# A change to a kernel

A Trainium2 kernel in Tile. Each change is traced through the code before it is run; then its result is given, and at the end why.

## The inputs

From the reference program:

~~~python
D_MODEL = 1024
BATCH = 1
SEQ = 512
DEPTH = 2
HEAD_DIM = 64
ROT_DIM = HEAD_DIM // 4
ROPE_THETA = 500000.0
NORM_EPS = 1e-6
D_FF = 2816
MOBA_HEADS = 8
MOBA_BLOCK = 256
MOBA_TOPK = 3
MOBA_Q_CHUNK = 64
MOBA_WIDTH = MOBA_HEADS * HEAD_DIM
GMLP_GROUPS = 8
GMLP_GROUP_DIM = 64
GMLP_CHUNK = 128
GMLP_WIDTH = GMLP_GROUPS * GMLP_GROUP_DIM
EVEN_IN = 3 * MOBA_WIDTH + 2 * GMLP_WIDTH
EVEN_OUT = MOBA_WIDTH + GMLP_WIDTH
DIFF_HEADS = 8
DIFF_QK_DIM = HEAD_DIM
DIFF_V_DIM = 2 * HEAD_DIM
DIFF_QK_WIDTH = DIFF_HEADS * 2 * DIFF_QK_DIM
DIFF_WIDTH = DIFF_HEADS * DIFF_V_DIM
ODD_IN = 2 * DIFF_QK_WIDTH + DIFF_WIDTH
DIFF_Q_BLOCK = 128
N_EVEN = (DEPTH + 1) // 2
N_ODD = DEPTH // 2
kernel_name = 'hybrid_moba_gmlp_diffattn_macaron'
_gather_blocks = jax.vmap(jax.vmap(lambda tab, idx: tab[idx]))
_drawn_inputs = setup_inputs
def setup_inputs(seed: int = 0) -> dict:
    key = jax.random.key(seed)
    ks = iter(jax.random.split(key, 32))
    nrm = lambda shape, scale: jax.random.normal(next(ks), shape, jnp.float32) * scale
    gain = lambda shape: 1.0 + nrm(shape, 0.02)
    return {
        'x': nrm((BATCH, SEQ, D_MODEL), 1.0),
        'ffn_pre_norm': gain((DEPTH, D_MODEL)),
        'ffn_pre_w_gate': nrm((DEPTH, D_MODEL, D_FF), D_MODEL ** -0.5),
        'ffn_pre_w_up': nrm((DEPTH, D_MODEL, D_FF), D_MODEL ** -0.5),
        'ffn_pre_w_down': nrm((DEPTH, D_FF, D_MODEL), D_FF ** -0.5),
        'mix_norm': gain((DEPTH, D_MODEL)),
        'ffn_post_norm': gain((DEPTH, D_MODEL)),
        'ffn_post_w_gate': nrm((DEPTH, D_MODEL, D_FF), D_MODEL ** -0.5),
        'ffn_post_w_up': nrm((DEPTH, D_MODEL, D_FF), D_MODEL ** -0.5),
        'ffn_post_w_down': nrm((DEPTH, D_FF, D_MODEL), D_FF ** -0.5),
        'even_w_in': nrm((N_EVEN, D_MODEL, EVEN_IN), D_MODEL ** -0.5),
        'even_w_out': nrm((N_EVEN, EVEN_OUT, D_MODEL), EVEN_OUT ** -0.5),
        'gmlp_ln_g': gain((N_EVEN, GMLP_GROUPS, GMLP_GROUP_DIM)),
        'gmlp_ln_b': nrm((N_EVEN, GMLP_GROUPS, GMLP_GROUP_DIM), 0.02),
        'gmlp_w_s': nrm((N_EVEN, GMLP_GROUPS, GMLP_CHUNK, GMLP_CHUNK), GMLP_CHUNK ** -0.5),
        'gmlp_b_s': 1.0 + nrm((N_EVEN, GMLP_GROUPS, GMLP_CHUNK), 0.02),
        'odd_w_in': nrm((N_ODD, D_MODEL, ODD_IN), D_MODEL ** -0.5),
        'odd_w_out': nrm((N_ODD, DIFF_WIDTH, D_MODEL), DIFF_WIDTH ** -0.5),
        'diff_lambda_q1': nrm((N_ODD, DIFF_QK_DIM), 0.1),
        'diff_lambda_k1': nrm((N_ODD, DIFF_QK_DIM), 0.1),
        'diff_lambda_q2': nrm((N_ODD, DIFF_QK_DIM), 0.1),
        'diff_lambda_k2': nrm((N_ODD, DIFF_QK_DIM), 0.1),
        'diff_subln_g': gain((N_ODD, DIFF_V_DIM)),
        'final_norm': gain((D_MODEL,)),
    }
def setup_inputs(seed=0):
    import zlib
    import numpy as np
    out = dict(_drawn_inputs(seed))
    spreads = {}
    factors = {'ffn_pre_norm': 4.38,
     'mix_norm': 2.799,
     'ffn_post_norm': 5.684,
     'gmlp_ln_g': 21.991,
     'gmlp_ln_b': 22.312,
     'gmlp_b_s': 6.495,
     'diff_lambda_q2': 2.931,
     'diff_subln_g': 56.296,
     'final_norm': 8.488}
    for name, (base, spread) in spreads.items():
        noise = np.random.default_rng([zlib.crc32(name.encode()), seed]).standard_normal(out[name].shape)
        drawn = base * np.exp(spread * noise) if base else spread * noise
        out[name] = __import__('jax').numpy.asarray(drawn.astype(out[name].dtype))
    for name, factor in factors.items():
        out[name] = (out[name] * factor).astype(out[name].dtype)
    return out
~~~

## The kernel

This version passes the check below. Parts that the changes do not touch are left out, as marked.

~~~python
import math
from contextlib import ExitStack
import numpy as np
import concourse.bass as bass
import concourse.tile as tile
from concourse import mybir
from concourse.masks import make_identity
from concourse._compat import with_exitstack
F32 = mybir.dt.float32
F32R = mybir.dt.float32r
I32 = mybir.dt.int32
AF = mybir.ActivationFunctionType
OP = mybir.AluOpType
AX = mybir.AxisListType
P = 128
T = 512
D = 1024
KT = D // P
TT = T // P
FF = 2816
NF = FF // P
HF = NF // 2
EPS = 1e-6
BIG = 3.0e38
LAMBDA_INIT = 0.8 - 0.6 * math.exp(-0.3 * 1)
@with_exitstack
def trunk_kernel(ctx: ExitStack, tc: tile.TileContext, a, out):
    nc = tc.nc
    const = ctx.enter_context(tc.tile_pool(name="const", bufs=1))
    act = ctx.enter_context(tc.tile_pool(name="act", bufs=1))
    sm = ctx.enter_context(tc.tile_pool(name="sm", bufs=2))
    ps = ctx.enter_context(tc.tile_pool(name="ps", bufs=8, space=bass.MemoryType.PSUM))
    def bank(name):
        return ps.tile([P, 512], F32, name=name, tag="bank")
    BUFS = {"r2": 28, "h": 19, "tmp": 7, "row": 4}
    def t2k(tag, name, dt=F32):
        return act.tile([P, T], dt, name=name, tag=tag, bufs=BUFS[tag])
    def tmp(name, dt=F32):
        return t2k("tmp", name, dt)
    def w4(name, dt=F32):
        return act.tile([P, 2, T], dt, name=name, tag="w4", bufs=14)
    EB = 3
    EV = (2, 4, 5)
    EV0 = (5, 9, 10)
    OD = (3, 4, 6, 7, 9, 10)
    class Item:
        def __init__(self, loads, raw, pre=None, frees=1, free_pre=0, ahead=0, post=None):
            self.loads, self.raw, self.pre, self.frees, self.free_pre = loads, raw, pre, frees, free_pre
            self.ahead, self.post = ahead, post
    class Stream:
        def __init__(self):
            self.slots, self.items, self.pend = [], [], {}
            self.tokens, self.need, self.loaded, self.live = [], [], 0, 0
            self.pres, self.halves, self.cur, self.mids = 0, [], 0, []
            self.raws = 2
            self.rounded, self.moved = [], []
            self.behind = None
        def item(self, it):
            self.items.append(it)
            if not it.loads:
                self.need.append(len(self.tokens))
                return
            at = len(self.tokens) - it.ahead
            self.tokens[at:at] = it.loads
            self.need = [n + len(it.loads) if n > at else n for n in self.need]
            self.need.append(max(self.need[-1:] + [at + len(it.loads)]))
        def add(self, items, fn, dense=False, raws=2, ahead=3):
            first = len(self.items)
            for it in items:
                self.item(it)
            self.slots.append((first, len(self.items), fn, dense, raws, ahead))
        def later(self, n, fn, front=False):
            fns = self.pend.setdefault(self.cur + n, [])
            fns.insert(0 if front else len(fns), fn)
        def load(self, must, may):
            must = self.need[min(must, len(self.items)) - 1] if must else 0
            may = self.need[min(may, len(self.items)) - 1]
            while self.loaded < must or (self.loaded < may and self.live < self.raws):
                self.moved.append(self.tokens[self.loaded]())
                self.loaded += 1
                self.live += 1
        def pre_to(self, n):
            while self.pres < min(n, len(self.items)):
                it = self.items[self.pres]
                self.load(self.pres + 1, self.pres + 1)
                self.pres += 1
                if it.pre:
                    it.pre()
                self.live -= it.free_pre
        def split_to(self, n):
            while len(self.halves) < min(n, len(self.items)):
                i = len(self.halves)
                self.pre_to(i + 1)
                it = self.items[i]
                raw = it.raw()
                hi, lo = w4("w_hi", F32R), w4("w_lo", F32R)
                hi, lo = [t.rearrange("p n t -> p (n t)")[:, :raw.shape[1]] for t in (hi, lo)]
                self.rounded.append(nc.scalar.activation(hi, raw, AF.Copy))
                if self.behind is None:
                    nc.vector.tensor_sub(lo, raw, hi.bitcast(F32))
                else:
                    with tc.issue_after(self.behind.ins):
                        nc.vector.tensor_sub(lo, raw, hi.bitcast(F32))
                    self.behind = None
                self.live -= it.frees
# ... lines 106 to 108 left out
        def run(self):
            for i, (first, end, fn, dense, raws, ahead) in enumerate(self.slots):
                self.raws = raws
                if dense:
# ... lines 113 to 126 left out
        def step(self):
            self.cur += 1
            mids, self.mids = self.mids, []
            for aux in self.pend.pop(self.cur, []) + mids:
                aux()
        def drain(self):
            while self.pend or self.mids:
                self.step()
    st = Stream()
    def chunk(*srcs, mixed=None):
        keep = {}
        def load():
            t = w4("w_raw").rearrange("p n t -> p (n t)")
            o = 0
            if mixed:
                v = t.rearrange("p (e q c) -> p e q c", q=2, c=mixed)
                for q, s in enumerate(srcs):
                    done = nc.sync.dma_start(v[:, :, q], s.rearrange("p (e c) -> p e c", c=mixed))
                keep["raw"] = t
                return done
            for s in srcs:
                done = nc.sync.dma_start(t[:, o:o + s.shape[1]], s)
                o += s.shape[1]
            keep["raw"] = t[:, :o]
            return done
        return Item([load], lambda: keep["raw"])
    def mm3(o, sh, sl, mh, ml, first, last):
        nc.tensor.matmul(o, sh, mh, start=first, stop=False)
        nc.tensor.matmul(o, sh, ml, start=False, stop=False)
        nc.tensor.matmul(o, sl, mh, start=False, stop=last)
    gains = const.tile([P, 7, KT], F32, name="gains")
    nc.scalar.dma_start(gains, a["gains"])
    xs = act.tile([P, KT, T], F32, name="x")
# ... lines 160 to 162 left out
    nc.sync.dma_start(x[0], a["xT"][0])
    for q, s in enumerate(cuts):
        for c in range(2):
            (nc.sync if q + c else nc.scalar).dma_start(first_raws[c][:, s], a["gu0"][0, c][:, s])
# ... lines 167 to 175 left out
    neg_gains = const.tile([P, 7, KT], F32, name="neg_gains")
    nc.vector.tensor_scalar(neg_gains, gains, -1.0, None, op0=OP.mult)
    ident = const.tile([P, P], F32, name="ident")
    make_identity(nc, ident)
    eps1 = const.tile([P, 1], F32, name="eps1")
    nc.vector.memset(eps1, EPS)
    ones1 = const.tile([P, 1], F32, name="ones1")
    nc.vector.memset(ones1, 1.0)
    def rsqrt(dst, src, scale, n, plus=EPS):
        v, y, a, b = [sm.tile([P, n], F32, name=f"rs{i}") if n <= 32 else tmp(f"rs{i}") for i in range(4)]
# ... lines 186 to 196 left out
    class Norm:
        def __init__(self, idx):
            self.idx = idx
            self.hi, self.lo = {}, {}
            self.acc = self.row = None
        def gain(self, k):
            return gains[:, self.idx, k:k + 1]
        def split(self, k):
            g = self.gain(k)
            hi, lo = t2k("r2", "xh", F32R), t2k("r2", "xl", F32R)
            nc.scalar.activation(hi, x[k], AF.Copy, scale=g)
            self.rest_of = nc.vector.scalar_tensor_tensor(lo, x[k], g, hi.bitcast(F32), op0=OP.mult, op1=OP.subtract)
            self.hi[k], self.lo[k] = hi, lo
        def square(self, k):
            new = self.acc is None
            if new:
                self.acc = t2k("row", "acc")
            sq = self.acc if new else tmp("sq")
            nc.scalar.activation(sq, x[k], AF.Square)
            if not new:
                nc.vector.tensor_add(self.acc, self.acc, sq)
        def feed(self, k):
            self.split(k)
            self.square(k)
        def sums(self):
            pc = bank("pc")
            for t in range(TT):
                nc.tensor.matmul(pc[:, t:t + 1], self.acc[:, t * P:(t + 1) * P], ones1, start=True, stop=True)
            self.col = sm.tile([P, TT], F32, name="rcol", bufs=2)
            self.root = rsqrt(self.col, pc[:, :TT], 1.0 / D, TT)
        def spread(self):
            self.row = bcast_row(self.col, "R")
        def finish_soon(self, wait=1, gap=1):
            self.ready = st.cur + wait + gap
            st.later(wait, self.sums)
            st.later(wait + gap, self.spread)
    LO, HI = slice(0, 256), slice(256, 512)
    KLO, KHI = (0, 1, 2, 3), (4, 5, 6, 7)
    ORDER = (0, 4, 1, 5, 2, 6, 3, 7)
    class SevenNorm(Norm):
        def __init__(self, idx):
            super().__init__(idx)
            self.xt, self.rest = {}, {}
        def halves(self, t, src):
            nc.scalar.activation(t[:, 0], src, AF.Copy)
            nc.vector.tensor_sub(t[:, 1], src, t[:, 0].bitcast(F32))
        def whole(self, p):
            k, q = KLO[p], KHI[p]
            for c, i, s in ((1, k, LO), (2, q, LO), (3, q, HI)):
                self.xt[c, p] = (self.hi[i][:, s], self.lo[i][:, s])
# ... lines 247 to 268 left out
        def last_sums(self):
            for p in range(4):
                k = KLO[p]
                t = (self.hi[k][:, HI], self.lo[k][:, HI])
                nc.scalar.activation(t[0], self.rest[p], AF.Copy)
                nc.vector.tensor_sub(t[1], self.rest[p], t[0].bitcast(F32))
                self.xt[4, p] = t
    def bcast_row(col, name, keep_psum=False):
        pr = bank("pr")
        for t in range(TT):
            nc.tensor.transpose(pr[:, t * P:(t + 1) * P], col[:, t:t + 1].to_broadcast([P, P]), ident)
        if keep_psum:
            return pr
        row = t2k("row", name)
        nc.scalar.activation(row, pr, AF.Copy)
        return row
    def split(src, name, tag):
        return split_into(t2k(tag, name + "h", F32R), t2k(tag, name + "l", F32R), src)
    def split_into(hi, lo, src):
        nc.scalar.activation(hi, src, AF.Copy)
        nc.vector.tensor_sub(lo, src, hi.bitcast(F32))
        return hi, lo
    def project(b, w, norm, ks=range(KT)):
        for k in ks:
            s = slice(k * P, (k + 1) * P)
            mm3(b, w[0][:, s], w[1][:, s], norm.hi[k], norm.lo[k], k == 0, k == KT - 1)
    BANK = {1: "A", 6: "A", 7: "A", 4: "A", 2: "B", 5: "D", 3: "D"}
    class Seven:
        def __init__(self, n, order):
            self.n, self.order = n, order
            self.raw, self.bank = {}, {}
        def load(self, name, *quarters):
            def go():
                t = self.raw[name] = w4("w_raw").rearrange("p n t -> p (n t)")[:, :2 * self.n * P]
                for i, q in enumerate(quarters):
                    dst, src = self.source(t, *q)
                    if i == 0:
                        nc.sync.dma_start(dst, src)
                    else:
                        nc.gpsimd.dma_start(dst, src, accum_op=OP.add)
            return go
        def item(self, c):
            r = self.raw
            def raw(n):
                return lambda: r[n]
            def add(dst, other):
                return lambda: nc.vector.tensor_add(r[dst], r[dst], r[other])
            if c == 1:
                return Item([self.load("a11", (0, 0))], raw("a11"), frees=0)
            if c == 2:
                known = self.order > 1
                return Item([] if known else [self.load("a12", (0, 1))], raw("a12"), frees=int(known or self.order == 0))
            if c == 3:
                if self.order == 0:
                    return Item([], raw("z"))
                known = self.order == 1
                return Item([] if known else [self.load("a12", (0, 1))], raw("z"), add("z", "a12"), free_pre=int(known))
            if c == 4:
                return Item([self.load("a22", (1, 1))], raw("a22"))
            if c == 5:
                return Item([self.load("z", (1, 0), (1, 1))], raw("z"), frees=0, ahead=1)
            if c == 6:
                def post():
                    dst, s = self.source(r["z"], 0, 1)
                    nc.gpsimd.dma_start(dst, s, accum_op=OP.add)
                return Item([], raw("z"), add("z", "a11"), frees=0, free_pre=1, post=post if self.order == 0 else None)
            return Item([self.load("c", (0, 0), (1, 0))], raw("c"), ahead=1)
        def slot(self, c):
            name, new = BANK[c], c in (1, 2, 5)
            def fn(w):
                if new:
                    self.bank[name] = bank("p" + name)
                b = self.bank[name]
                go = {"skip_group_check": True}
                for p in range(self.n):
                    t = self.moving(c, p)
                    for j in range(2):
                        o = b[:, j * 256:(j + 1) * 256]
                        s = slice((j * self.n + p) * P, (j * self.n + p + 1) * P)
                        nc.tensor.matmul(o, w[0][:, s], t[0], start=new and p + j == 0, stop=False, **go)
                        nc.tensor.matmul(o, w[0][:, s], t[1], start=False, stop=False, **go)
                        nc.tensor.matmul(o, w[1][:, s], t[0], start=False, stop=p == self.n - 1, **go)
                for n, aux in self.after(c):
                    st.later(n, aux, c == 6)
            return fn
        def add(self, c, raws=7):
            st.add([self.item(c)], self.slot(c), dense=True, raws=raws)
    def pair(ap):
        return ap.rearrange("p (g t) -> p g t", g=2)
    PARTS = ((0, 3), (3, 6), (6, 9), (9, HF))
    def ffn(which, norm, feed):
        gu, wd = a[f"gu{which}"], a[f"wd{which}"]
        plain = 1 if which else 2
        H, G = {}, {}
        spare = {}
        def gu_tile():
            return act.tile([P, 2, T], F32, name="gu", tag="e", bufs=3)
        def h_tile(c=None):
            if c not in (2, 4):
                return t2k("h", "h", F32R)
            if c == 2:
                spare["t"] = w4("h", F32R)
            return spare["t"][:, (2, 4).index(c)]
        def seven(s):
            return s < PARTS[-1][0]
        def product_of(f, s=slice(0, T)):
            g = G[f]
            nc.vector.tensor_mul(g[:, 1, s], g[:, 1, s], g[:, 0, s])
        def last(s):
            return any(s == e - 1 for _, e in PARTS)
        def parts(hi, lo, src):
            nc.scalar.activation(hi, src, AF.Copy)
            nc.vector.tensor_sub(lo, src, hi.bitcast(F32))
        def operand(s, c, src):
            t = h_tile(c if last(s) else None).rearrange("p (n t) -> p n t", n=2)
            parts(t[:, 0], t[:, 1], src)
            H[c, s] = (t[:, 0], t[:, 1])
        def operands(s, cs, src):
            hi, lo = h_tile(), h_tile()
            parts(hi, lo, src)
            for c, t in zip(cs, (LO, HI)):
                H[c, s] = (hi[:, t], lo[:, t])
        def whole_split(f):
            H[f] = split(G[f][:, 1], "h", "h")
        def quarter(s, m, half):
            return G[s + m * HF][:, 1, half]
        sums = {}
        def sums_57(s):
            t = tmp("h57")
            nc.vector.tensor_sub(t[:, LO], quarter(s, 0, LO), quarter(s, 0, HI))
            nc.vector.tensor_sub(t[:, HI], quarter(s, 1, HI), quarter(s, 0, HI))
            operands(s, (5, 7), t)
            sums[s] = t
        def sum_6(s):
            t = tmp("h64")
            nc.vector.scalar_tensor_tensor(t[:, LO], quarter(s, 0, LO), -1.0, sums[s][:, HI],
                                           op0=OP.mult, op1=OP.subtract)
            sums[s] = t
        def sum_4(s):
            t = sums[s]
            nc.vector.scalar_tensor_tensor(t[:, HI], quarter(s, 1, LO), -1.0, t[:, LO],
                                           op0=OP.mult, op1=OP.subtract)
        def first_operands(s):
            operand(s, 1, quarter(s, 0, LO))
            sums_57(s)
        def other_operands(s):
            operands(s, (2, 3), G[s + HF][:, 1])
            sum_6(s)
            sum_4(s)
            operands(s, (6, 4), sums[s])
        def behind_tap(s):
            if which and s == plain:
                with tc.issue_after(steps[s + 1].tap.ins):
                    other_operands(s)
            else:
                other_operands(s)
        class Up(Seven):
            def __init__(self, s):
                super().__init__(4, int(last(s)))
                self.s, self.seven = s, seven(s)
                self.late = last(s) and seven(s)
                self.v = {}
            def source(self, t, m, half):
                return (t.rearrange("p (g c) -> p g c", g=2),
                        gu[self.s + m * HF].rearrange("g p c -> p g c")[:, :, half * T:(half + 1) * T])
            def moving(self, c, p):
                return norm.xt[c, p]
            def after(self, c):
                s = self.s
                if c in (1, 6):
                    return [(1, lambda: self.copied(c))]
                if c == 2:
                    return [(1, self.c11)]
                if c == 7:
                    return [(1, self.c22)]
                if c == 3:
                    if self.late:
                        return [(1, self.c12), (2, lambda: sums_57(s)), (3, self.sixth)]
                    if last(s):
                        return [(1, self.c12), (2, lambda: product_of(s)), (2, lambda: whole_split(s))]
                    return [(1, self.c12), (2, lambda: product_of(s))] + (
                        [(2, lambda: first_operands(s)), (3, lambda: behind_tap(s))] if self.seven
                        else [(3, lambda: whole_split(s))])
                if c == 4:
                    if self.late:
                        return [(1, self.c21), (2, lambda: product_of(s + HF, LO)), (3, self.second),
                                (4, lambda: operand(s, 4, sums[s][:, HI]))]
                    if last(s):
                        return [(1, self.c21), (1, lambda: product_of(s + HF)), (1, lambda: whole_split(s + HF))]
                    return [(1, self.c21), (2, lambda: product_of(s + HF))] + (
                        [] if self.seven else [(3, lambda: whole_split(s + HF))])
                return []
            def copied(self, c):
                v = tmp("v")
                self.tap = nc.scalar.activation(v, self.bank["A"], AF.Copy, scale=-1.0 if c == 7 else 1.0)
                self.v[c] = pair(v)
            def row(self, s):
                return norm.row[:, None, s].to_broadcast([P, 2, s.stop - s.start])
            def c11(self):
                g = G[self.s] = gu_tile()
                nc.vector.tensor_add(g[:, :, LO], self.v[1], pair(self.bank["B"]))
                if self.late:
                    nc.vector.tensor_mul(g[:, :, LO], g[:, :, LO], self.row(LO))
                    self.quarter_done(0, LO)
                    st.later(1, lambda: operand(self.s, 1, quarter(self.s, 0, LO)))
            def quarter_done(self, m, s):
                g = G[self.s + m * HF]
                nc.scalar.activation(g[:, 0, s], g[:, 0, s], AF.Silu)
                product_of(self.s + m * HF, s)
            def c22(self):
                self.copied(7)
                t = G[self.s + HF] = gu_tile()
                g = t[:, :, HI]
                nc.vector.tensor_sub(g, self.v[7], pair(self.bank["D"]))
                nc.vector.tensor_mul(g, g, self.row(HI))
                if self.late:
                    self.quarter_done(1, HI)
                    st.later(1, lambda: operand(self.s, 3, quarter(self.s, 1, HI)))
            def c12(self):
                g = G[self.s]
                nc.vector.tensor_add(g[:, :, HI], self.v[6], pair(self.bank["D"]))
                if self.late:
                    nc.vector.tensor_mul(g[:, :, HI], g[:, :, HI], self.row(HI))
                    self.quarter_done(0, HI)
                else:
                    nc.vector.tensor_mul(g, g, norm.row[:, None].to_broadcast([P, 2, T]))
                    nc.scalar.activation(g[:, 0], g[:, 0], AF.Silu)
            def c21(self):
                g = G[self.s + HF]
                nc.vector.scalar_tensor_tensor(g[:, :, LO], pair(self.bank["A"]), -1.0,
                                               self.row(LO), op0=OP.mult, op1=OP.mult)
                s = LO if self.late else slice(0, T)
                nc.scalar.activation(g[:, 0, s], g[:, 0, s], AF.Silu)
            def sixth(self):
                sum_6(self.s)
                operand(self.s, 6, sums[self.s][:, LO])
            def second(self):
                operand(self.s, 2, quarter(self.s, 1, LO))
                sum_4(self.s)
        class Down(Seven):
            def __init__(self, d, s0, s1):
                super().__init__(s1 - s0, 2)
                self.d, self.s0, self.cols = d, s0, slice(s0 * P, s1 * P)
            def source(self, t, m, half):
                d = self.d + 2 * m
                return (t.rearrange("p (d c) -> p d c", d=2),
                        wd[half, d:d + 2].rearrange("d p c -> p d c")[:, :, self.cols])
            def moving(self, c, p):
                return H[c, self.s0 + p]
            def after(self, c):
                m, half, sign = {1: (0, LO, 1), 2: (0, LO, 1), 5: (1, HI, -1), 6: (0, HI, 1),
                                 7: (1, HI, -1), 3: (0, HI, 1), 4: (1, LO, -1)}[c]
                def go():
                    o = xs[:, self.d + 2 * m:self.d + 2 * m + 2, half]
                    nc.vector.scalar_tensor_tensor(o, pair(self.bank[BANK[c]]), 0.5 * sign, o,
                                                   op0=OP.mult, op1=OP.add)
                return [(1, go)]
        def down(ds, s0, s1):
            n = s1 - s0
            late = (s1 - 1, s1 - 1 + HF)
            def fn(*ws):
                py = {}
                order = [s for s in range(s0, s1)] + [s + HF for s in range(s0, s1)]
                runs = [order] if len(ds) == 1 else [[f for f in order if f not in late], list(late)]
                for r, fs in enumerate(runs):
                    for d, w in zip(ds, ws):
                        if r == 0:
                            py[d] = bank("py")
                        for f in fs:
                            i = (f - s0) if f < HF else n + f - HF - s0
                            s = slice(i * P, (i + 1) * P)
                            mm3(py[d], w[0][:, s], w[1][:, s], *H[f], r == 0 and f == fs[0],
                                r == len(runs) - 1 and f == fs[-1])
                        if r == len(runs) - 1:
                            nc.vector.scalar_tensor_tensor(x[d], py[d], 0.5, x[d], op0=OP.mult, op1=OP.add)
                            feed(d)
                            if which == 2 and d == ORDER[-1]:
                                st.behind = norms[4].rest_of
            return fn
        def down_halves(ds, s0, s1, root):
            n = s1 - s0
            order = [s for s in range(s0, s1)] + [s + HF for s in range(s0, s1)]
            def fn(*ws):
# ... lines 552 to 554 left out
                for t in (LO, HI):
                    for j, d in enumerate(ds):
                        w = ws[j // 2]
                        for f in order:
# ... lines 559 to 562 left out
                            nc.tensor.matmul(py[d][:, t], w[0][:, s], hi[:, t],
                                             start=t == LO and f == order[0], stop=False, **go)
                            nc.tensor.matmul(py[d][:, t], w[0][:, s], lo[:, t], start=False, stop=False, **go)
                            nc.tensor.matmul(py[d][:, t], w[1][:, s], hi[:, t], start=False,
# ... lines 567 to 571 left out
        def product(f, pg, pu):
            t = G[f] = gu_tile()
            g, u = t[:, 0], t[:, 1]
            nc.vector.tensor_mul(g, pg, norm.row)
            nc.scalar.activation(g, g, AF.Silu)
            nc.vector.tensor_mul(u, pu, norm.row)
            nc.vector.tensor_mul(u, u, g)
            if f >= HF:
                st.later(1, lambda: first_operands(f - HF))
                st.later(2, lambda: other_operands(f - HF))
        banks = {}
        def x_sums(p):
            if which > 0:
                return norm.sums_for(p)
            with tc.issue_after((st.rounded[p // 2 + 1] if p < 3 else norm.root).ins):
                norm.sums_for(p)
        def squares(n):
            with tc.issue_after(st.rounded[n].ins):
                for k in range(4 * n, 4 * n + 4):
                    norm.square(k)
        def first(wg, wu):
            if which == 0:
                squares(0)
                st.later(1, lambda: squares(1))
                norm.finish_soon(4, 1)
            else:
# ... lines 598 to 612 left out
            for p in range(4):
                norm.whole(p)
            st.later(wait, lambda: product(0, pg, pu))
            for p in range(4):
                st.later(p + (2 if which == 0 and p == 3 else 1), lambda p=p: x_sums(p))
        def gate(f):
            def fn(w):
                banks[f] = bank("pg")
                project(banks[f], w, norm)
            return fn
        def up(f):
            def fn(w):
                b = bank("pu")
                project(b, w, norm)
                st.later(max(1, norm.ready - st.cur), lambda: product(f, banks[f], b))
                if f == HF + plain - 1:
                    st.later(4 if which else 2, norm.last_sums)
            return fn
        def add(items, fn, raws=7, dense=1, ahead=3):
            st.add(items, fn, dense=dense, raws=raws, ahead=ahead)
# ... lines 633 to 643 left out
        for s0, s1 in PARTS:
            for s in range(max(s0, plain), s1):
                for c in (5, 6, 2, 7, 1, 3, 4) if last(s) else (5, 6, 2, 7, 1, 4, 3):
                    if c == 1:
                        if s + 1 < HF and (s == plain or s > s0):
                            steps[s + 1].add(1)
                    elif c == 2 and which and s == plain:
                        continue
                    elif s == plain or s > s0 or c in (3, 4):
# ... lines 653 to 660 left out
            if which < 3:
                for ds in [ORDER[:2]] + [(d,) for d in ORDER[2:]]:
                    add([chunk(wd[0, d][:, cols], wd[1, d][:, cols]) for d in ds], down(ds, s0, s1), 5,
                        ahead=2 if which == 2 and ds == ORDER[-1:] else 3)
                continue
            add([chunk(wd[0, d][:, cols], wd[1, d][:, cols]) for d in ORDER[:2]], down(ORDER[:2], s0, s1), 5)
            add([chunk(*[wd[m, d][:, cols] for d in ORDER[i:i + 2] for m in range(2)]) for i in (2, 4, 6)],
                down_halves(ORDER[2:], s0, s1, lambda g: nc.scalar.activation(warm1[:1], g, AF.Sqrt, scale=0.0, bias=eps1[:1])), 5)
    def out_proj(w, halves, hi, lo, norm):
        py = {}
        def mul(d, ws, ks):
            for k in ks:
                s = slice(((d % 2) * 4 + k % 4) * P, ((d % 2) * 4 + k % 4 + 1) * P)
                mm3(py[d], ws[0][:, s], ws[1][:, s], hi[k], lo[k],
                    k == halves[0][0], k == halves[1][-1])
        def done(d):
            nc.vector.tensor_add(x[d], py[d], x[d])
            norm.split(d)
            if d < 4:
                st.later(2, lambda: norm.square(d))
            else:
                norm.square(d)
        def begin(p):
            def fn(ws):
                for d in (2 * p, 2 * p + 1):
                    py[d] = bank("py")
                    mul(d, ws, halves[0])
            return fn
        def end(p):
            def fn(ws):
                for d in (2 * p, 2 * p + 1):
                    mul(d, ws, halves[1])
                    done(d)
            return fn
        def end_early(wa, wb):
            done_ks = {d: [] for d in range(4)}
            for k in halves[1]:
                for d in range(4):
                    if k in hi:
                        mul(d, (wa, wb)[d // 2], [k])
                        done_ks[d].append(k)
                st.step()
            st.drain()
            for d in range(4):
                mul(d, (wa, wb)[d // 2], [k for k in halves[1] if k not in done_ks[d]])
                done(d)
        st.add([chunk(w[0, 0])], begin(0))
# ... lines 708 to 710 left out
        st.add([chunk(w[2, 1])], end(2), raws=4)
        st.add([chunk(w[3, 0])], begin(3), raws=4)
        st.add([chunk(w[3, 1])], end(3), raws=5)
    mask = const.tile([P, 512], F32, name="mask")
# ... lines 715 to 717 left out
    SWAP = list(range(8, 16)) + list(range(8)) + list(range(16, 32))
    def rope_tables(norm):
        both = []
        for n in range(2):
            t = t2k("row", "rope")
            nc.sync.dma_start(t, a["rope"][:, n])
            nc.gpsimd.tensor_mul(t, t, norm.row)
            both.append(t)
        return both
    HALF = (slice(0, 64), slice(64, P))
    def two(name, dt=F32):
        return w4(name, dt)
    def rotated(pq, tables, place, at_once=False):
        cr, sr = tables
        sw, q = tmp("sw"), tmp("q")
        nc.vector.stream_shuffle(sw, pq, SWAP)
        nc.vector.tensor_mul(q, pq, cr)
        nc.vector.tensor_mul(sw, sw, sr)
        nc.vector.tensor_add(q, q, sw)
        if at_once:
            place(q)
        else:
            st.mids.append(lambda: place(q))
    class Pair:
        def __init__(self):
            self.QS, self.KH, self.KL = [], [], []
        def q(self, q):
            for h in range(2):
                own, other = HALF[h], HALF[1 - h]
                t = t2k("r2", "qs", F32R)
                nc.scalar.activation(t[own], q[own], AF.Copy)
                nc.vector.tensor_sub(t[other], q[own], t[own].bitcast(F32))
                self.QS.append(t)
        def k(self, k):
# ... lines 752 to 755 left out
            def move():
                with tc.issue_after(st.moved[-1].ins):
                    nc.sync.dma_start(u[a].bitcast(F32), t[b].bitcast(F32))
                    nc.sync.dma_start(u[b].bitcast(F32), t[b].bitcast(F32))
                nc.gpsimd.dma_start(t[b].bitcast(F32), t[a].bitcast(F32))
            st.later(1, move)
            for w in (t, u):
                self.KH.append(w[:, 0])
                self.KL.append(w[:, 1])
        def scores(self, c, su, o, ebufs):
            nm = sm.tile([P, TT], F32, name="nm")
# ... lines 767 to 780 left out
            all_e = act.tile([P, 10 * P], F32, name="e", tag="e", bufs=ebufs)
# ... lines 782 to 819 left out
    def attend_tokens(v, pt):
        o = bank("o")
        for j in range(TT):
            for i in range(j, TT):
                s = slice(i * P, (i + 1) * P)
                nc.tensor.matmul(o[:, s], pt[j][:, (i - j) * P:(i - j + 1) * P], v[j], start=i == 0,
                                 stop=i == j, skip_group_check=True)
        return o
    def project_tokens(w, norm, begin, evac):
# ... lines 829 to 844 left out
        for c in range(4):
            st.add([chunk(w[c])], part(c))
    def qk_slots(w, norm, tables, pair, hold, after, soon=False):
        def fn(o):
            def go(ws):
                b = bank("pq")
                project(b, ws, norm)
                def evac():
                    rotated(b, tables(), pair.k if o == 0 else pair.q, o == 0 and soon)
                    if o == 1 and hold:
                        st.later(1, after)
                    elif o == 1:
                        after()
                if hold:
                    st.later(hold - o, evac)
                else:
                    evac()
# ... lines 862 to 864 left out
    def even_mixer(norm, then):
# ... lines 866 to 869 left out
        s2 = sm.tile([P, TT, 8], F32, name="ln_s2", bufs=1)
        rs = sm.tile([P, TT, 8], F32, name="ln_rs", bufs=1)
        def begin():
            norm.finish_soon(2)
            st.later(4, lambda: box.update(rope=rope_tables(norm)))
            for c in range(2):
                ws = tmp("ws")
# ... lines 877 to 883 left out
            ln = sm.tile([P, 2, 4], F32, name="ln", bufs=1)
# ... lines 885 to 887 left out
            bs = act.tile([P, T], F32, name="bs", tag="e", bufs=EB)
# ... lines 889 to 892 left out
            def biases():
                for c in range(2):
                    b = bank("prow")
                    nc.tensor.matmul(b, one, wsh[c], start=True, stop=False)
                    nc.tensor.matmul(b, one, wsl[c], start=False, stop=True)
                    for i in range(4):
                        m, r = 2 * c + i // 2, slice(i % 2 * 64, i % 2 * 64 + 64)
                        nc.vector.scalar_tensor_tensor(bs[r, m], b[r, i * P:(i + 1) * P], ln[r, 1, m:m + 1],
                                                       bs[r, m], op0=OP.mult, op1=OP.add)
            st.later(4, biases)
        def by_group(g):
            return g.rearrange("p (g d) -> p g d", d=64)
        def evac_gate(b):
            gv = [two("gv") for _ in range(2)]
            for t in range(TT):
                g = gv[t // 2][:, t % 2]
                nc.scalar.activation(g, b[t], AF.Gelu_apprx_tanh, scale=norm.col[:, t:t + 1])
                cen[t] = g
            for t in range(TT):
                st.later(1 + t // 2, lambda t=t: center(t))
                st.later(4 + t // 2, lambda t=t: finish_gate(t))
            st.later(3, lambda: rsqrt(rs.rearrange("p t g -> p (t g)"), s2.rearrange("p t g -> p (t g)"),
                                      1.0 / 64, TT * 8))
        def center(t):
            g = cen[t]
            mean = sm.tile([P, 8], F32, name="ln_m")
            nc.vector.tensor_reduce(mean, by_group(g), axis=AX.X, op=OP.add)
            nc.vector.tensor_scalar(mean, mean, 1.0 / 64, None, op0=OP.mult)
            nc.vector.tensor_tensor(by_group(g), by_group(g), mean[:, :, None].to_broadcast([P, 8, 64]),
                                    op=OP.subtract)
            sq = tmp("sq")
            nc.scalar.activation(sq, g, AF.Square)
            nc.vector.tensor_reduce(s2[:, t], by_group(sq), axis=AX.X, op=OP.add)
        def finish_gate(t):
            g = cen[t]
            nc.vector.tensor_tensor(by_group(g), by_group(g),
                                    rs[:, t, :, None].to_broadcast([P, 8, 64]), op=OP.mult)
            split_gate(t)
        def split_gate(t):
            gh[t], gl[t] = split(cen[t], "g", "h")
        def unit(c):
            def fn(ws):
                b = bank("pu")
                project(b, ws, norm)
                if c % 2 == 0:
                    box["u"] = two("u")
                w = box["u"][:, c % 2]
                nc.vector.tensor_mul(w, b, norm.row)
                nc.scalar.activation(w, w, AF.Gelu_apprx_tanh)
                u[c] = w
            return fn
# ... lines 944 to 967 left out
        def begin_values():
            for m in range(4):
                st.later(1 + m, lambda m=m: mix_group(m))
        def evac_values(b):
            vs = [[t2k("h", "vs", F32 if t == TT - 1 else F32R).rearrange("p (h n d) -> p h n d", h=4, n=2)
# ... lines 973 to 975 left out
            for t in range(TT):
                c = norm.col[:, t:t + 1]
                for i, v in enumerate(vs[t]):
                    p = b[t][:, i * 256:(i + 1) * 256].rearrange("p (h d) -> p h d", h=4)
                    nc.scalar.activation(v[:, :, 0], p, AF.Copy, scale=c)
# ... lines 981 to 985 left out
        def attend_half(h, pt):
            o = bank("o")
            for j in range(TT):
                v = box["v"][j][h // 4][:, h % 4].rearrange("p n d -> p (n d)")
                for i, part in enumerate(pt[j] if j < TT - 1 else pt[j][:1]):
                    nc.tensor.matmul(o[:, j * P:], v, part, start=j + i == 0, stop=j == TT - 1)
            return o
        def head(p, pair, h):
            keep = {}
            def s():
                keep["su"] = sm.tile([P, TT], F32, name="su")
                keep["e"] = pair.scores(h, keep["su"], 0, EB)
                su = keep["su"]
                nc.vector.reciprocal(su, su)
                for i, e in enumerate(keep["e"]):
                    if i == TT - 1:
                        nc.vector.tensor_scalar(e, e, su[:, i:i + 1], None, op0=OP.mult)
                    else:
                        nc.scalar.activation(e, e, AF.Copy, scale=su[:, i:i + 1])
            def t():
                keep["pt"] = transposed(keep["e"])
            def o():
                o_ = attend_half(2 * p + h, keep["pt"])
                rest = tmp("orest")
                nc.scalar.activation(rest[:64], o_[64:], AF.Copy)
                if h == 0:
                    box["o", p] = tmp("osum")
                r = slice(h * 64, h * 64 + 64)
                nc.vector.tensor_add(box["o", p][r], o_[:64], rest[:64])
                if h == 1:
                    mh[p], ml[p] = split(box["o", p], "m", "h")
            for n, fn in zip(EV0 if p == 0 else EV, (s, t, o)):
                st.later(n + h, fn)
        def pair_slots(p):
            pair = Pair()
            qk_slots(a["eqk"][p], norm, lambda: box["rope"], pair, 0,
                     lambda: [head(p, pair, h) for h in range(2)], p > 0)
# ... lines 1023 to 1030 left out
    def odd_mixer(norm, then):
        mh, ml = {}, {}
        box = {}
        def begin():
            norm.finish_soon()
            st.later(2, lambda: box.update(rope=rope_tables(norm)))
            lv = tmp("lv")[:, :256].rearrange("p (n d) -> p n d", d=64)
            nc.sync.dma_start(lv, a["lam"])
            lp = tmp("lp")[:, :128].rearrange("p (n d) -> p n d", d=64)
            nc.vector.tensor_mul(lp, lv[:, 0:2], lv[:, 2:4])
            ld = sm.tile([P, 2], F32, name="ld", bufs=1)
            nc.vector.tensor_reduce(ld, lp, axis=AX.X, op=OP.add)
            nc.scalar.activation(ld, ld, AF.Exp)
            neg_lam = sm.tile([P, 1], F32, name="neg_lam", bufs=1)
            nc.vector.tensor_sub(neg_lam, ld[:, 1:2], ld[:, 0:1])
            nc.vector.tensor_scalar(neg_lam, neg_lam, -LAMBDA_INIT, None, op0=OP.add)
            sg = sm.tile([P, 1], F32, name="sg", bufs=1)
# ... lines 1048 to 1050 left out
            box["eps"] = sm.tile([P, TT, 8], F32, name="ln_s2", bufs=1)
        def head(h, pair):
            keep = {}
            def s0():
                keep["su"] = sm.tile([P, 2 * TT], F32, name="su2")
                keep["e0"] = pair.scores(0, keep["su"], 0, EB)
            def s1():
                su = keep["su"]
                e0, e1 = keep["e0"], pair.scores(1, su, TT, EB)
                ratio = sm.tile([P, TT], F32, name="su")
                nc.vector.reciprocal(ratio, su[:, TT:])
                nc.vector.scalar_tensor_tensor(ratio, ratio, box["neg_lam"], su[:, :TT], op0=OP.mult, op1=OP.mult)
                for i in range(TT):
                    nc.vector.scalar_tensor_tensor(e0[i], e1[i], ratio[:, i:i + 1], e0[i],
                                                   op0=OP.mult, op1=OP.add)
                nc.vector.scalar_tensor_tensor(box["eps"][:, :, h], su[:, :TT], EPS, su[:, :TT], op0=OP.mult, op1=OP.mult)
            def t():
                keep["pt"] = transposed(keep["e0"], True)
            def o():
                o_ = attend_tokens([v[:, (h % 4) * P:(h % 4 + 1) * P] for v in box["v", h // 4]], keep["pt"])
                keep["o"] = t2k("r2", "o")
                nc.scalar.activation(keep["o"], o_, AF.Copy)
                sq = tmp("sq")
                nc.scalar.activation(sq, o_, AF.Square)
                keep["sq"] = sq
            def c():
                ss = sm.tile([P, TT], F32, name="oss")
                nc.vector.tensor_reduce(ss, keep["sq"].rearrange("p (t d) -> p t d", d=P), axis=AX.X, op=OP.add)
                col = sm.tile([P, TT], F32, name="ocol")
                rsqrt(col, ss, 1.0 / P, TT, box["eps"][:, :, h])
                o_ = keep["o"].rearrange("p (t d) -> p t d", d=P)
                nc.vector.tensor_tensor(o_, o_, col[:, :, None].to_broadcast([P, TT, P]), op=OP.mult)
# ... lines 1083 to 1095 left out
            for n, fn in zip(OD, (s0, s1, t, o, c, r)):
                st.later(n + int(fn is r and h < 7), fn)
        def values_of_four(q):
            b = []
            def part(c):
                def fn(w):
                    if c == 0:
                        b.extend(bank("pv") for _ in range(TT))
                    for k in (2 * c, 2 * c + 1):
                        s = slice(k % 2 * 512, k % 2 * 512 + 512)
                        for t in range(TT):
                            r = slice(t * P, (t + 1) * P)
                            mm3(b[t], norm.hi[k][:, r], norm.lo[k][:, r], w[0][:, s], w[1][:, s],
                                k == 0, k == KT - 1)
                    if c == 3:
                        evac()
                return fn
            def evac():
                box["v", q] = [t2k("h", "v") for _ in range(TT)]
                for t, v in enumerate(box["v", q]):
                    nc.scalar.activation(v, b[t], AF.Copy, scale=norm.col[:, t:t + 1])
            for c in range(4):
# ... lines 1118 to 1142 left out
    twice = const.tile([P, KT], F32, name="twice")
    nc.vector.tensor_scalar(twice, gains[:, last.idx], 2.0, None, op0=OP.mult)
    def scaled(k, s):
        nc.scalar.activation(x[k][:, s], x[k][:, s], AF.Copy, scale=twice[:, k:k + 1])
    def last_feed(k, s=slice(0, T)):
        n = s.stop - s.start
        go = {"skip_group_check": True}
        sq = tmp("sq")[:, :n]
        if k not in ends:
            if last.acc is None:
                last.acc = t2k("row", "acc")
# ... lines 1154 to 1171 left out
        r, v, y, both = [sm.tile([P, n // P], F32, name=f"rs{i}") for i in range(4)]
# ... lines 1173 to 1213 left out
    st.loaded = st.pres = 2
    st.moved = [None, None]
    st.halves += parts
    st.run()
def _stationary(w):
    n = w.shape[1] // P
    return w.reshape(KT, P, n, P).transpose(2, 1, 0, 3).reshape(n, P, KT * P)
def _two(w0, w1):
    return np.stack([_stationary(w0), _stationary(w1)], 1)
def _moving(w):
    return w.reshape(4, 2, P, 512).transpose(0, 2, 1, 3).reshape(4, P, 1024)
def _pairs(w):
    return w.reshape(2, 4, P, 4, 256).transpose(3, 0, 2, 1, 4).reshape(4, 2, P, 1024)
def _out(w, order):
    v = w.reshape(2, 4, P, 4, 2, P).transpose(3, 0, 2, 4, 1, 5).reshape(4, 2, P, 1024)
    return v[:, order]
def _down(w):
    return w.reshape(2, HF, P, KT, P).transpose(0, 3, 2, 1, 4).reshape(2, KT, P, HF * P)
def _rope():
    f32 = np.float32
    inv = (f32(1.0) / (f32(500000.0) ** (np.arange(0, 16, 2, dtype=f32) / f32(16)))).astype(f32)
    ang = (np.arange(T, dtype=f32)[:, None] * inv[None, :]).astype(f32)
    c, s = np.cos(ang).astype(f32).T, np.sin(ang).astype(f32).T
    cos, sin = np.ones((P, T), f32), np.zeros((P, T), f32)
    for h in (0, 64):
        cos[h:h + 8], cos[h + 8:h + 16] = c, c
        sin[h:h + 8], sin[h + 8:h + 16] = -s, s
    return np.stack([cos, sin], 1)
def kernel(**inputs):
# ... lines 1243 to 1271 left out
    for name, v in a.items():
        v = np.ascontiguousarray(v)
        arrays[f"in_{name}"] = v
        aps[name] = nc.dram_tensor(f"in_{name}", v.shape, mybir.dt.from_np(v.dtype), kind="ExternalInput").ap()
    out = nc.dram_tensor("out", (KT, P, T), F32, kind="ExternalOutput").ap()
# ... lines 1277 to 1282 left out
~~~

## The check

Each version is built for the chip and then run in the instruction-level simulator with its race detector on. The run must end, and the outputs must be finite and agree with the reference within bounds. A version can fail by a data race, a semaphore race, a deadlock, NaN or inf, wrong values, a read of memory that it has not written, or a refusal by the build. The simulator fills memory that was never written with NaN and refuses most reads of bytes that still belong to an earlier tile. Tile gives a tile its slot at its first write; tiles of one tag take their slots in the order in which the code first writes them, while other ready work may be reordered; a deadlock over slots is found when the kernel is built.

## Change 1, to the kernel above

~~~diff
--- before.py
+++ after.py
@@ -296,7 +296,7 @@
     class Seven:
         def __init__(self, n, order):
             self.n, self.order = n, order
-            self.raw, self.bank = {}, {}
+            self.raw, self.bank, self.allocs = {}, {}, []
         def load(self, name, *quarters):
             def go():
                 t = self.raw[name] = w4("w_raw").rearrange("p n t -> p (n t)")[:, :2 * self.n * P]
@@ -349,7 +349,7 @@
                         nc.tensor.matmul(o, w[0][:, s], t[1], start=False, stop=False, **go)
                         nc.tensor.matmul(o, w[1][:, s], t[0], start=False, stop=p == self.n - 1, **go)
                 for n, aux in self.after(c):
-                    st.later(n, aux, c == 6)
+                    st.later(n, aux, n == 1 and aux not in self.allocs)
             return fn
         def add(self, c, raws=7):
             st.add([self.item(c)], self.slot(c), dense=True, raws=raws)
@@ -428,6 +428,7 @@
                 self.s, self.seven = s, seven(s)
                 self.late = last(s) and seven(s)
                 self.v = {}
+                self.allocs = [self.c11, self.c22]
             def source(self, t, m, half):
                 return (t.rearrange("p (g c) -> p g c", g=2),
                         gu[self.s + m * HF].rearrange("g p c -> p g c")[:, :, half * T:(half + 1) * T])
@@ -440,7 +441,7 @@
                 if c == 2:
                     return [(1, self.c11)]
                 if c == 7:
-                    return [(1, self.c22)]
+                    return [(1, lambda: self.copied(c)), (1, self.c22)]
                 if c == 3:
                     if self.late:
                         return [(1, self.c12), (2, lambda: sums_57(s)), (3, self.sixth)]
@@ -476,7 +477,6 @@
                 nc.scalar.activation(g[:, 0, s], g[:, 0, s], AF.Silu)
                 product_of(self.s + m * HF, s)
             def c22(self):
-                self.copied(7)
                 t = G[self.s + HF] = gu_tile()
                 g = t[:, :, HI]
                 nc.vector.tensor_sub(g, self.v[7], pair(self.bank["D"]))
~~~

### Trace

1. The hunks.
- Hunk 1: `Seven` gets `allocs = []`.
- Hunk 2: the `front` flag of `st.later` becomes `n == 1 and aux not in self.allocs` in place of `c == 6`. It touches the trace order of readers of tag "bank" (8 slots) and the first writes of "tmp" (7), "e" (3), "h", "w4".
- Hunk 3: `Up.allocs = [self.c11, self.c22]`.
- Hunks 4, 5: `copied(7)` moves out of `c22` into its own callback. It touches `v[7]`, bank A, `self.tap`.

2. Membership. Bound methods of one object compare equal, so `c11` and `c22` are found in `allocs` and still append. Newly fronted at n == 1: `copied(1)`, `copied(7)`, `c12`, `c21`, every `Down.go`, and the n == 1 lambdas of last steps. `insert(0, fn)` reverses several fronted entries from one list.

3. c == 7. `copied(7)` goes to the front and `c22` to the end, so `v[7]` is written before `tensor_sub(g, self.v[7], ...)`. Both sit in the same pending step as before, so bank A is read before slot 4 or slot 3 is traced, as before. Closed.

4. Which steps take which branch. HF = 11. `PARTS` ends give last(s) for s = 2, 5, 8, 10. `seven(s)` is s < 9. So `late` holds for 2, 5, 8; s = 10 is last and not late; s = 9 is neither last nor seven.

5. s = 0..9, n == 1 lists. For c = 3 and c = 4 each list has exactly one entry with n == 1 (`c12` or `c21`); the others have n ≥ 2 and still append. Does moving `c12` forward skip a producer? It needs `v[6]` and `G[s]` from `c11`; slots 6 and 2 come at least two slots earlier in both orders, (5,6,2,7,1,3,4) and (5,6,2,7,1,4,3). `c21` needs `G[s+HF]` from `c22` (slot 7), with slot 1 of the next step, or slot 3, in between; if slot 4 directly followed 7, `c22` would still be popped one step earlier. Lines of `run` and of the slot loop are partly left out. The late chains (`sums_57`, `sixth`, `second`) only see their producers earlier. These close.

6. s = 10, c == 3: `[(1, c12), (2, product_of), (2, whole_split)]`. Only `c12` is fronted; the two others append in order. Correct.

7. s = 10, c == 4: `[(1, self.c21), (1, lambda: product_of(s + HF)), (1, lambda: whole_split(s + HF))]`. None is in `allocs`, all have n == 1. Three `insert(0)` calls give the list [whole_split(21), product_of(21), c21]. Before the change the order was c21, product_of, whole_split. Tile derives dependencies from trace order, so the data follows this reversed order.

8. What `whole_split(21)` reads. `split(G[21][:, 1], "h", "h")` does an activation Copy of `G[21][:, 1]`, shape [128, 512]. `G[21]` is allocated in `c22`, which writes only `t[:, :, HI]`, columns 256..511 of both planes. Columns 0..255 are written by `c21`: `scalar_tensor_tensor(g[:, :, LO], pair(self.bank["A"]), ...)`. Could another path write them? `product(f, ...)` fills whole tiles, but it serves the `plain` steps (s < 1 or 2), not s = 10. `quarter_done` runs only if late. So the first read of `G[21][:, 1, 0:256]` comes before any write under this tile.

9. What those bytes hold. Tag "e" has 3 slots, cycled through by `G[f]` for earlier s (two tiles per step), so by s = 10 the slot holds bytes of an earlier gate/up tile. For this activation Copy the simulator refuses a read of bytes that still belong to an earlier tile; NaN fill would apply only to a never-used slot, which is not this case. This happens in the first FFN (`which == 0`) on every schedule. Were it let through, `H[21]` would lack silu and the product, giving wrong values later.

10. Remaining places. `Down.go`: one entry per list, so no reversal; adds into `xs` commute up to rounding, and each still reads its bank in the step after its slot. Slot pressure: `copied(1)` takes a "tmp" slot earlier within a step, ahead of `sums_57`, which can raise the live count among 7 by about one. A slot cycle would show at build time; the full count needs lines left out of `run` and cannot be formed. `behind_tap` uses `steps[s+1].tap`, still traced before the block, so the edge points backward.

11. Weighing. Certain: the read of `G[21][:, 1, LO]` before `c21` writes it, from the reversed list at s = 10. Possible and earlier: a build-time deadlock over "tmp", not shown by the printed lines. The forecast is a refused read of a stale "e" slot in the first FFN.

Verdict before the run: it reads memory that it has not written, or goes out of bounds (chance of passing: 3 in 100).

### Result

The version read memory that it had not written, or went out of bounds.

~~~text
RuntimeError: Attempt to read data for sbuf tensor gu_3865 (id: 514) accessed memory that's potentially conflicting with
  - gu_3373 (line 365, id: 460)
~~~

## Trying a fix

Steps 7 to 9 found this: `gu_3865` (id 514) is likely `G[21]`, read ahead of `c21`, and `gu_3373` (id 460, line 365) the earlier tile on its slot. A repair must front only the bank reader, which heads each list, and append its dependants.

~~~diff
--- before.py
+++ after.py
@@ -349,6 +349,6 @@
                         nc.tensor.matmul(o, w[0][:, s], t[1], start=False, stop=False, **go)
                         nc.tensor.matmul(o, w[1][:, s], t[0], start=False, stop=p == self.n - 1, **go)
-                for n, aux in self.after(c):
-                    st.later(n, aux, n == 1 and aux not in self.allocs)
+                for i, (n, aux) in enumerate(self.after(c)):
+                    st.later(n, aux, i == 0 and n == 1 and aux not in self.allocs)
             return fn
         def add(self, c, raws=7):
~~~

At s = 10 only `c21` goes to the front; `product_of` and `whole_split` append behind it, so both halves of `G[21]` are written before the read. `copied(7)` still precedes `c22`, and `c12` and every `Down.go` stay fronted. The build already accepted the fronted order, and the two appended callbacks return to their passing order, so a new slot cycle over "h" or "tmp" is unlikely. A second fault hidden behind the refused read is the remaining risk. Chance of passing: 88 in 100.

The patched version passed the check.

The pass confirms that appending `product_of` and `whole_split` cures the refused read; the patched version was not run on a chip. `c21` stays in front. The try's "must front only the bank reader" is too strong: fronting all three entries in their listed order would also put the write before the read. `c22` reads bank D too, and stays appended. No second place shows the slip.

## Why change 1 failed

Tile takes dependencies from trace order, so a producer that is traced after its reader protects nothing; the read then meets whatever the slot held before. In the original kernel `c == 6` was false for the three entries of `c == 4` at s = 10, and all were appended in order. By the code a chip would be harmed too (not run): `H[21]` would hold stale columns and lack the Silu and the product.

The trace in hindsight. Steps 7 to 9 decided it and hold. Step 2 has one slip: it counts every `Down.go` as newly fronted, but the one for `c == 6` was already fronted by the old flag. This does not touch the fault. Steps 5 and 10 rested on left-out lines of `run` and the slot loop, and said so. The doubt about a slot cycle over "tmp" is settled: the failing version got through the build, and the patched version, which keeps `copied(1)` and `copied(7)` at the front along with `c12`, `c21` and `Down.go`, passed. The placing "in the first FFN" follows from the code, but the message does not name the FFN.

To carry over. When a change widens the condition for inserting deferred callbacks at the front of a list, write out the new order of each step that gets such an insert: entries of one list are reversed, and all of them move ahead of callbacks that earlier slots had queued for that step. Then check that each read of a tile still follows the write of those columns, and that no write has moved ahead of a read that needs the old data.
